# A change to a kernel

A Trainium2 kernel in Tile. Each change is traced through the code before it is run; then its result is given, and at the end why.

## The inputs

From the reference program:

~~~python
D_MODEL = 1024
BATCH = 1
SEQ = 512
DEPTH = 1
HEAD_DIM = 64
NSA_HEADS = 8
NSA_KV = 2
SWA_HEADS = 8
SWA_KV = 1
CMP_STRIDE = 16
CMP_LEN = 2 * CMP_STRIDE
CMP_HIDDEN = 256
SEL_LEN = 64
SEL_TOPN = 16
SEL_LOCAL = 2
NSA_WINDOW = 512
SWA_WINDOW = 128
Q_BLOCK = 128
D_FF = 2816
ROPE_THETA = 10000.0
RMS_EPS = 1e-6
FFN_HALF = 0.5
NEG_INF = -1e30
FORCE = 1e9
NSA_Q_W = NSA_HEADS * HEAD_DIM
NSA_KV_W = NSA_KV * HEAD_DIM
NSA_GATE_W = 3 * NSA_HEADS
SWA_Q_W = SWA_HEADS * HEAD_DIM
SWA_KV_W = SWA_KV * HEAD_DIM
IN_WIDTHS = (NSA_Q_W, NSA_KV_W, NSA_KV_W, NSA_KV_W, NSA_KV_W, NSA_KV_W, NSA_KV_W, NSA_GATE_W,
             SWA_Q_W, SWA_KV_W, SWA_KV_W, D_MODEL, D_MODEL)
kernel_name = 'hybrid_nsa_swa_sink_macaron'
_drawn_inputs = setup_inputs
def setup_inputs(seed: int = 0) -> dict:
    key = jax.random.key(seed)
    ks = jax.random.split(key, 24)
    f32 = jnp.float32
    def w(k, shape, fan_in):
        return jax.random.normal(k, shape, f32) * fan_in ** -0.5
    def gain(k, shape):
        return 1.0 + 0.02 * jax.random.normal(k, shape, f32)
    w_in_width = sum(IN_WIDTHS)
    return {
        'x': jax.random.normal(ks[0], (BATCH, SEQ, D_MODEL), f32),
        'positions': jnp.broadcast_to(jnp.arange(SEQ, dtype=jnp.int32), (BATCH, SEQ)),
        'norm_ffn1': gain(ks[1], (DEPTH, D_MODEL)),
        'ffn1_gate': w(ks[2], (DEPTH, D_MODEL, D_FF), D_MODEL),
        'ffn1_up': w(ks[3], (DEPTH, D_MODEL, D_FF), D_MODEL),
        'ffn1_down': w(ks[4], (DEPTH, D_FF, D_MODEL), D_FF),
        'norm_mix': gain(ks[5], (DEPTH, D_MODEL)),
        'w_in': w(ks[6], (DEPTH, D_MODEL, w_in_width), D_MODEL),
        'cmp_pe_k': 0.1 * jax.random.normal(ks[7], (DEPTH, CMP_LEN, HEAD_DIM), f32),
        'cmp_k_w1': w(ks[8], (DEPTH, CMP_LEN * HEAD_DIM, CMP_HIDDEN), CMP_LEN * HEAD_DIM),
        'cmp_k_w2': w(ks[9], (DEPTH, CMP_HIDDEN, HEAD_DIM), CMP_HIDDEN),
        'cmp_pe_v': 0.1 * jax.random.normal(ks[10], (DEPTH, CMP_LEN, HEAD_DIM), f32),
        'cmp_v_w1': w(ks[11], (DEPTH, CMP_LEN * HEAD_DIM, CMP_HIDDEN), CMP_LEN * HEAD_DIM),
        'cmp_v_w2': w(ks[12], (DEPTH, CMP_HIDDEN, HEAD_DIM), CMP_HIDDEN),
        'swa_sinks': jax.random.normal(ks[13], (DEPTH, SWA_HEADS), f32),
        'w_branch_a': w(ks[14], (DEPTH, NSA_Q_W, D_MODEL), NSA_Q_W),
        'w_branch_b': w(ks[15], (DEPTH, SWA_Q_W, D_MODEL), SWA_Q_W),
        'w_out': w(ks[16], (DEPTH, D_MODEL, D_MODEL), D_MODEL),
        'norm_ffn2': gain(ks[17], (DEPTH, D_MODEL)),
        'ffn2_gate': w(ks[18], (DEPTH, D_MODEL, D_FF), D_MODEL),
        'ffn2_up': w(ks[19], (DEPTH, D_MODEL, D_FF), D_MODEL),
        'ffn2_down': w(ks[20], (DEPTH, D_FF, D_MODEL), D_FF),
        'norm_final': gain(ks[21], (D_MODEL,)),
    }
def setup_inputs(seed=0):
    import zlib
    import numpy as np
    out = dict(_drawn_inputs(seed))
    spreads = {}
    factors = {'norm_ffn1': 6.123,
     'norm_mix': 8.0,
     'cmp_pe_k': 8.0,
     'cmp_pe_v': 21.508,
     'swa_sinks': 64.0,
     'norm_ffn2': 7.318,
     'norm_final': 7.504}
    for name, (base, spread) in spreads.items():
        noise = np.random.default_rng([zlib.crc32(name.encode()), seed]).standard_normal(out[name].shape)
        drawn = base * np.exp(spread * noise) if base else spread * noise
        out[name] = jnp.asarray(drawn.astype(out[name].dtype))
    for name, factor in factors.items():
        out[name] = (out[name] * factor).astype(out[name].dtype)
    return out
~~~

## The kernel

This version passes the check below. Parts that the changes do not touch are left out, as marked.

~~~python
import math
from contextlib import ExitStack
from itertools import chain
import concourse.bass as bass
import concourse.tile as tile
from concourse import mybir
from concourse._compat import with_exitstack
F32 = mybir.dt.float32
F32R = mybir.dt.float32r
I32 = mybir.dt.int32
AF = mybir.ActivationFunctionType
OP = mybir.AluOpType
AX = mybir.AxisListType
S = 512
D = 1024
KD = D // 128
DFF = 2816
NF = DFF // 128
EPS = 1e-6
THIRDS = ((0, 8), (8, 16), (16, 22))
# ... lines 21 to 26 stand in the diff
TWO_PI = 2 * math.pi
MAGIC = 1.5 * 2.0 ** 23
def parts(x):
    out = []
    for _ in range(3):
# ... lines 32 to 39 left out
def f32(ap):
    return ap.bitcast(F32)
class Weights:
    SLOTS = 4
    AHEAD = 2
    RAW = 4
    def __init__(self, tc, ctx):
        self.nc = tc.nc
        self.raw_pool = ctx.enter_context(tc.tile_pool(name="wraw", bufs=self.RAW))
        pool = ctx.enter_context(tc.tile_pool(name="wring", bufs=1))
        self.hi = pool.tile([128, self.SLOTS, 8, 128], F32R, name="whi")
        self.lo = pool.tile([128, self.SLOTS, 8, 128], F32R, name="wlo")
        self.blocks = []
# ... lines 53 to 58 stand in the diff
        while len(self.raw) <= n and len(self.raw) < len(self.blocks):
            ap, nk, ncol = self.blocks[len(self.raw)]
            t = self.raw_pool.tile([128, 8, 128], F32, name="raw")
            self.nc.sync.dma_start(t[:, :nk, :ncol], ap)
            self.raw.append(t)
    def prep(self, n):
        nc = self.nc
        while self.prepped <= n and self.prepped < len(self.blocks):
            i = self.prepped
            self.load(i + self.RAW - 1)
            _, nk, ncol = self.blocks[i]
            src = self.raw[i][:, :nk, :ncol]
# ... lines 71 to 77 stand in the diff
        self.prep(i + self.AHEAD)
        self.pos += 1
        s = i % self.SLOTS
        return self.hi[:, s], self.lo[:, s]
    def next_pair(self):
        i = self.pos
        assert i % 2 == 0
        self.prep(i + 1 + self.AHEAD)
        self.pos += 2
        s = i % self.SLOTS
        return self.hi[:, s:s + 2], self.lo[:, s:s + 2]
def flat(t):
    return t.rearrange("p a b -> p (a b)")
def dram(ap, offset, pattern):
    return bass.AP(tensor=ap.tensor, offset=ap.offset + offset, ap=pattern)
def cols(w, width, r0, nk, c0, n):
    return dram(w, r0 * width + c0, [[width, 128], [128 * width, nk], [1, n]])
# ... lines 95 to 98 left out
    def add(self, *gens):
        self.queue.extend(gens)
# ... lines 101 to 110 left out
    def until(self, n):
        while len(self.queue) > n:
            for _ in self.queue.pop(0):
                pass
@with_exitstack
def layer(ctx, tc, a, out, dbg=None):
    nc = tc.nc
    tensor, scalar, vector, gpsimd = nc.tensor, nc.scalar, nc.vector, nc.gpsimd
    const = ctx.enter_context(tc.tile_pool(name="const", bufs=1))
    main = ctx.enter_context(tc.tile_pool(name="main", bufs=1))
    psum = ctx.enter_context(tc.tile_pool(name="psum", bufs=2, space=bass.MemoryType.PSUM))
    W = Weights(tc, ctx)
# ... lines 123 to 132 stand in the diff
        tensor.matmul(out, lhsT, rhs, start=start, stop=stop)
# ... lines 134 to 142 stand in the diff
                W.plan(cols(a[f"ffn{n}_down"], D, f0 * 128, f1 - f0, d * 128, 128), f1 - f0)
    def plan_in(c0, n):
# ... lines 145 to 151 stand in the diff
    for n in ("cmp_k_w1", "cmp_v_w1"):
# ... lines 153 to 160 stand in the diff
        W.plan(cols(a["w_branch_a"], D, 0, 4, d * 128, 128), 4)
    for d in range(KD):
        plan_in(C_GA + d * 128, 128)
        plan_in(C_GB + d * 128, 128)
# ... lines 165 to 169 left out
    uh = main.tile([128, KD, S], F32R, name="uh")
    ul = main.tile([128, KD, S], F32R, name="ul")
    G = main.tile([128, 16, S], F32R, name="G")
# ... lines 173 to 178 stand in the diff
    vector.memset(mhalf, -0.5)
    gpsimd.affine_select(ident, ones, pattern=[[-1, 128]], compare_op=OP.is_equal, fill=0.0, base=0,
                         channel_multiplier=1)
# ... lines 182 to 187 left out
    tkc = const.tile([128, 4, 64], F32, name="tkc")
    tks = const.tile([128, 4, 64], F32, name="tks")
# ... lines 190 to 192 left out
    sink = const.tile([128, 2, 8], F32, name="sink")
    mask_n = const.tile([128, 512], F32, name="mask_n")
    mask_s = const.tile([128, 256], F32, name="mask_s")
    mask_c = const.tile([128, 4, 32], F32, name="mask_c")
    seen = const.tile([128, 1], F32, name="seen")
    fold = const.tile([128, 192], F32, name="fold")
    s2, fold_e, fold_o = fold[:, 64:128], fold[:, 64:192], fold[:, 0:128]
    def build_masks():
# ... lines 201 to 208 left out
        gpsimd.memset(mask_c, 0.0)
        gpsimd.affine_select(mask_c, mask_c, pattern=[[128, 4], [-16, 32]], compare_op=OP.is_ge, fill=BIG,
                             base=-31, channel_multiplier=1)
# ... lines 212 to 219 stand in the diff
        pc = p.tile([128, 1], I32, name="pc")
        vector.memset(pc, 0)
# ... lines 222 to 229 left out
        vector.tensor_tensor(ang, p5[:, :, None].to_broadcast([128, 5, 32]),
                             inv[:, None, :].to_broadcast([128, 5, 32]), op=OP.mult)
        def times_rounded(dst, src, by):
            vector.tensor_scalar(dst, src, by, MAGIC, op0=OP.mult, op1=OP.add)
# ... lines 234 to 252 stand in the diff
        vector.tensor_scalar(m, ang, -1.0, None, op0=OP.mult)
        vector.tensor_tensor(m, m, ang, op=OP.max)
        vector.tensor_scalar(m, m, -1.0, HALF_PI, op0=OP.mult, op1=OP.add)
        for c in (0, 32):
            scalar.activation(cos[:, :, c:c + 32], m, AF.Sin)
    def norm_in(d, norm):
        g = gains[:, norm, d:d + 1]
        scalar.activation(uh[:, d], h[:, d], AF.Identity, scale=g)
        vector.scalar_tensor_tensor(ul[:, d], h[:, d], g, f32(uh[:, d]), op0=OP.mult, op1=OP.subtract)
        square(d)
    def square(d):
# ... lines 264 to 270 stand in the diff
        ps = tbank()
        for t in range(4):
            mm(ps[:, 0, t:t + 1], sqacc[:, t * 128:(t + 1) * 128], ones[:, :1], True, True)
# ... lines 274 to 277 left out
        b = temp.tile([128, 4], F32, name="nb", bufs=1)
        vector.tensor_tensor(b, y, y, op=OP.mult)
        vector.tensor_tensor(b, b, v, op=OP.mult)
        vector.tensor_scalar(b, b, -0.5, 1.5, op0=OP.mult, op1=OP.add)
        col = temp.tile([128, 4], F32, name="rcol", bufs=1)
# ... lines 283 to 289 stand in the diff
        for t in range(4):
            mm(ps[:, t], ones, dg[:, t], True, True)
        scalar.copy(r_b, flat(ps))
    def mm3(ps, w, x, n):
        (wh, wl), (xh, xl) = w, x
        for k in range(n):
            mm(ps, wh[:, k], xh(k), k == 0, False)
            mm(ps, wh[:, k], xl(k), False, False)
# ... lines 298 to 323 stand in the diff
                vector.scalar_tensor_tensor(h[:, d], po, 0.5, h[:, d], op0=OP.mult, op1=OP.add)
                if third == 2:
                    after(d)
    with pool("temp1", 2) as temp, pool("start") as start:
# ... lines 328 to 330 left out
        for i, n in enumerate(("norm_ffn1", "norm_mix", "norm_ffn2", "norm_final")):
            nc.scalar.dma_start(rows[8 * i:8 * i + 8], dram(a[n], 0, [[128, 8], [1, 128]]))
# ... lines 333 to 358 stand in the diff
    with ExitStack() as mixing:
        temp = mixing.enter_context(pool("temp2"))
        qk = mixing.enter_context(pool("qk"))
        kv_stack = mixing.enter_context(ExitStack())
        kvp = kv_stack.enter_context(pool("kv"))
        ks_t = qk.tile([128, 2, S], F32R, name="ks_t")
        vs = qk.tile([128, 4, 128], F32R, name="vs")
        kc_t = qk.tile([128, 2, 64], F32R, name="kc_t")
        vc = qk.tile([32, 2, 128], F32R, name="vc")
        gate = qk.tile([128, 4, 24], F32, name="gate")
        nrow = qk.tile([128, 4], F32, name="nrow")
# ... lines 370 to 393 stand in the diff
                    for x in ("turn_a", "turn_b"))
            c = tc_[:, t0:t0 + nt, None, :].to_broadcast([128, nt, nh, 64])
            vector.tensor_tensor(o, src, c, op=OP.mult)
            for x, y in ((0, 32), (32, 0)):
                sn = ts_[:, t0:t0 + nt, None, x:x + 32].to_broadcast([128, nt, nh, 32])
                vector.tensor_tensor(b[..., x:x + 32], src[..., y:y + 32], sn, op=OP.mult)
            gpsimd.tensor_tensor(o, o, b, op=OP.add)
            return o
        def split_v(dst, src, t):
            scalar.activation(dst[..., 0:64], src, AF.Identity, scale=col[:, t:t + 1])
            vector.scalar_tensor_tensor(dst[..., 64:128], src, col[:, t:t + 1], f32(dst[..., 0:64]),
                                        op0=OP.mult, op1=OP.subtract)
        def twice(dst_h, dst_l, src, n):
            b = src[:, :, None, :].to_broadcast([src.shape[0], n, 2, 64])
            dh = dst_h.rearrange("p n (two d) -> p n two d", two=2)
            dl = dst_l.rearrange("p n (two d) -> p n two d", two=2)
            scalar.copy(dh, b)
            vector.tensor_tensor(dl, b, f32(dh), op=OP.subtract)
        def heads(ps, n=64):
            return ps.rearrange("p t (a d) -> p t a d", d=n)
        later = []
        def kv_done(ty, kd):
            def done(t0, ps):
                p = heads(ps)
                kk = rope(p[:, :, 0:2], t0, 2, 2, tkc, tks)
                for t in range(2):
                    twice(kd[:, t0 + t, :, 0], kd[:, t0 + t, :, 1], kk[:, t], 2)
                    split_v(v[:, ty, t0 + t], p[:, t, 2:4], t0 + t)
                if t0 == 2:
                    later.append(k_turn(ty, kd))
            return done
# ... lines 425 to 434 stand in the diff
                qq = rope(heads(ps), t0, 2, 4, tqc, tqs)
                ql = temp.tile([128, 2, 4, 128], F32R, name="ql")
                split(ql[..., 0:64], ql[..., 64:128], qq)
                later.append(q_turn(slot0 + t0, ql))
# ... lines 439 to 485 stand in the diff
            for g in range(2):
                ps = tbank()
# ... lines 488 to 534 left out
                    kb = cmp_p.tile([64, 64], F32, name="kb")
# ... lines 536 to 553 left out
        with pool("cmp", side="right") as cmp_p:
            kcv = cmp_p.tile([128, 4, 4, 128], F32, name="kcv")
            kd0 = G[:, 4:8].rearrange("p t (g n c) -> p t g n c", g=2, n=2)
            blk = [G[:, i:i + 4].rearrange("p n (j c) -> p (n j) c", c=128) for i in (8, 12)]
            def kcv_done(t0, ps):
                for t in range(2):
                    p = heads(ps)[:, t]
                    scalar.activation(kcv[:, t0 + t].rearrange("p a (two d) -> p a two d", two=2),
                                      p[:, :, None, :].to_broadcast([128, 4, 2, 64]), AF.Identity,
# ... lines 563 to 569 stand in the diff
            next(g)
            norm_rows(col)
            vector.tensor_scalar(nrow, col, -1.0, None, op0=OP.mult)
            rb = col[:, :, None].to_broadcast([128, 4, 64])
            for t_k, t_q, base in ((tkc, tqc, cos), (tks, tqs, sin)):
# ... lines 575 to 661 stand in the diff
            for i in range(4):
# ... lines 663 to 689 stand in the diff
                u.least = lambda hd, h0=u.h0: sink[:, 1, h0 + hd:h0 + hd + 1]
# ... lines 691 to 763 stand in the diff
            def ml(k):
                return pts[:, k] if k < 4 else more[:, k - 4]
            for d in range(KD):
# ... lines 767 to 781 left out
            for d in range(KD):
                ps = acc(False)
                mm3(ps, W.next(), m_in, KD)
                vector.tensor_tensor(h[:, d], ps, h[:, d], op=OP.add)
# ... lines 786 to 800 stand in the diff
                scalar.activation(o_t[:, t], o_t[:, t], AF.Identity, scale=col[:, t:t + 1])
            else:
                vector.tensor_scalar(o_t[:, t], o_t[:, t], col[:, t:t + 1], None, op0=OP.mult)
# ... lines 804 to 824 left out
~~~

## The check

Each version is built for the chip and then run in the instruction-level simulator with its race detector on. The run must end, and the outputs must be finite and agree with the reference within bounds. A version can fail by a data race, a semaphore race, a deadlock, NaN or inf, wrong values, a read of memory that it has not written, or a refusal by the build. The simulator fills memory that was never written with NaN and refuses most reads of bytes that still belong to an earlier tile. Tile gives a tile its slot at its first write; tiles of one tag take their slots in the order in which the code first writes them, while other ready work may be reordered; a deadlock over slots is found when the kernel is built.

## Change 1, to the kernel above

~~~diff
--- before.py
+++ after.py
@@ -21,6 +21,7 @@
 WIN = 3992
 C_Q, C_KC, C_SLC, C_WIN, C_GATE, C_SQ, C_SK, C_GA, C_GB = 0, 512, 768, 1024, 1280, 1304, 1816, 1944, 2968
 BIG = 1e30
+FILL = 0.6
 TOP = 3e38
 PI = 3.1415925
 HALF_PI = math.pi / 2
@@ -53,6 +54,7 @@
         self.raw = []
         self.prepped = 0
         self.pos = 0
+        self.low = tc.nc.vector
     def plan(self, ap, nk, nc=128):
         self.blocks.append((ap, nk, nc))
     def load(self, n):
@@ -71,7 +73,7 @@
             hi = self.hi[:, i % self.SLOTS, :nk, :ncol]
             lo = self.lo[:, i % self.SLOTS, :nk, :ncol]
             nc.scalar.copy(hi, src)
-            nc.vector.tensor_tensor(lo, src, f32(hi), op=OP.subtract)
+            self.low.tensor_tensor(lo, src, f32(hi), op=OP.subtract)
             self.prepped += 1
     def next(self):
         i = self.pos
@@ -123,10 +125,10 @@
     ctx.enter_context(tc.manual_schedule())
     turn = [0]
     def acc(filler=True):
-        turn[0] ^= 1
-        return psum.tile([128, 512], F32, name="acc" if filler or turn[0] else "o")
-    def tbank():
-        return psum.tile([128, 4, 128], F32, name="tp")
+        turn[0] += 1
+        return psum.tile([128, 512], F32, name="acc" if filler else ("acc", "o", "s")[turn[0] % 3])
+    def tbank(dtype=F32):
+        return psum.tile([128, 4, 128], dtype, name="tp")
     def pool(name, bufs=1, side="left"):
         return tc.tile_pool(name=name, bufs=bufs, side=side, reuse_waits="tile")
     def mm(out, lhsT, rhs, start, stop):
@@ -134,9 +136,9 @@
     def split(hi, lo, src):
         scalar.copy(hi, src)
         vector.tensor_tensor(lo, src, f32(hi), op=OP.subtract)
-    def plan_ffn(n):
+    def plan_ffn(n, begun=0):
         for f0, f1 in THIRDS:
-            for f in range(f0, f1):
+            for f in range(max(f0, begun), f1):
                 for w in ("gate", "up"):
                     W.plan(cols(a[f"ffn{n}_{w}"], DFF, 0, KD, f * 128, 128), KD)
             for d in range(KD):
@@ -145,7 +147,7 @@
         for c in range(c0, c0 + n, 128):
             m = min(128, c0 + n - c)
             W.plan(cols(a["w_in"], WIN, 0, KD, c, m), KD, m)
-    plan_ffn(1)
+    plan_ffn(1, 2)
     plan_in(C_KC, 256)
     plan_in(C_SLC, 256)
     plan_in(C_WIN, 256)
@@ -153,8 +155,8 @@
         for r in range(2):
             for c in range(2):
                 W.plan(cols(a[n], 256, r * 1024, 8, c * 128, 128), 8)
-    plan_in(C_GATE, 24)
     plan_in(C_SK, 128)
+    plan_in(C_GATE, 128)
     plan_in(C_Q, 512)
     plan_in(C_SQ, 512)
     for d in range(KD):
@@ -173,6 +175,7 @@
     sqacc = main.tile([128, S], F32, name="sqacc")
     r_b = main.tile([128, S], F32, name="r_b")
     ident = const.tile([128, 128], F32, name="ident")
+    ident_r = const.tile([128, 128], F32R, name="ident_r")
     ones = const.tile([128, 128], F32, name="ones")
     mhalf = const.tile([128, 4], F32, name="mhalf")
     vector.memset(ones, 1.0)
@@ -212,8 +215,6 @@
         gpsimd.affine_select(seen, ones[:, :1], pattern=[[0, 1]], compare_op=OP.is_ge, fill=0.0, base=-31,
                              channel_multiplier=1)
         gpsimd.memset(fold, 0.0)
-        vector.tensor_copy(fold[0:64, 64:128], ident[0:64, 0:64])
-        vector.tensor_copy(fold[64:128, 64:128], ident[64:128, 64:128])
     def rope_tables(p):
         inv = p.tile([128, 32], F32, name="inv")
         nc.scalar.dma_start(inv, dram(a["inv_freq"], 0, [[0, 128], [1, 32]]))
@@ -234,19 +235,24 @@
             vector.tensor_scalar(dst, dst, MAGIC, None, op0=OP.subtract)
         def less(dst, f, part, src):
             vector.scalar_tensor_tensor(dst, f, -part, src, op0=OP.mult, op1=OP.add)
+        yield
         times_rounded(n, ang, 1.0 / 65536)
         less(ang, n, 65536.0, ang)
         times_rounded(k, ang, 1.0 / TWO_PI)
         times_rounded(q, n, WRAP / TWO_PI)
+        yield
         for part in TWO_PI_PARTS:
             less(ang, k, part, ang)
+        yield
         for part, c in zip(TWO_PI_PARTS, WRAP_PARTS):
             vector.tensor_scalar(m, n, c, None, op0=OP.mult)
             less(m, q, part, m)
             vector.tensor_tensor(ang, ang, m, op=OP.add)
+            yield
         times_rounded(w, ang, 1.0 / TWO_PI)
         for part in TWO_PI_PARTS:
             less(ang, w, part, ang)
+        yield
         vector.tensor_scalar(ang, ang, PI, -PI, op0=OP.min, op1=OP.max)
         scalar.activation(sin[:, :, 0:32], ang, AF.Sin, scale=-1.0)
         scalar.activation(sin[:, :, 32:64], ang, AF.Sin)
@@ -264,7 +270,7 @@
         if d == 0:
             gpsimd.tensor_tensor(sqacc, h[:, d], h[:, d], op=OP.mult)
         else:
-            sq = temp.tile([128, S], F32, name="sq", bufs=1)
+            sq = temp.tile([128, S], F32, name="turn_a", bufs=1)
             gpsimd.tensor_tensor(sq, h[:, d], h[:, d], op=OP.mult)
             gpsimd.tensor_tensor(sqacc, sqacc, sq, op=OP.add)
     def norm_col():
@@ -283,7 +289,7 @@
         vector.tensor_tensor(col, y, b, op=OP.mult)
         return col
     def norm_rows(col):
-        dg = temp.tile([128, S], F32, name="sq", bufs=1).rearrange("p (t c) -> p t c", t=4)
+        dg = sqacc.rearrange("p (t c) -> p t c", t=4)
         for t in range(4):
             vector.tensor_scalar(dg[:, t], ident, col[:, t:t + 1], None, op0=OP.mult)
         ps = tbank()
@@ -298,26 +304,32 @@
             mm(ps, wl[:, k], xh(k), False, k == n - 1)
     u_in = (lambda k: uh[:, k]), (lambda k: ul[:, k])
     g_in = (lambda k: G[:, k]), (lambda k: G[:, 8 + k])
-    def ffn(after):
+    def swiglu(pg, pu, j):
+        z = temp.tile([128, S], F32, name="z")
+        vector.tensor_tensor(z, pg, r_b, op=OP.mult)
+        s = temp.tile([128, S], F32, name="s")
+        scalar.activation(s, z, AF.Silu)
+        t = temp.tile([128, S], F32, name="t")
+        vector.tensor_tensor(t, pu, r_b, op=OP.mult)
+        g = temp.tile([128, S], F32, name="g")
+        vector.tensor_tensor(g, s, t, op=OP.mult)
+        split(G[:, j], G[:, 8 + j], g)
+    def ffn(after, begun=(), side=None):
         for third, (f0, f1) in enumerate(THIRDS):
-            for f in range(f0, f1):
+            for f in range(f0 + (len(begun) if f0 == 0 else 0), f1):
                 pg = acc(False)
                 mm3(pg, W.next(), u_in, KD)
-                if f == 0:
+                if f == len(begun):
                     col = norm_col()
                 pu = acc(False)
                 mm3(pu, W.next(), u_in, KD)
-                if f == 0:
+                if f == len(begun):
                     norm_rows(col)
-                z = temp.tile([128, S], F32, name="z")
-                vector.tensor_tensor(z, pg, r_b, op=OP.mult)
-                s = temp.tile([128, S], F32, name="s")
-                scalar.activation(s, z, AF.Silu)
-                t = temp.tile([128, S], F32, name="t")
-                vector.tensor_tensor(t, pu, r_b, op=OP.mult)
-                g = temp.tile([128, S], F32, name="g")
-                vector.tensor_tensor(g, s, t, op=OP.mult)
-                split(G[:, f - f0], G[:, 8 + f - f0], g)
+                    for j, b in enumerate(begun):
+                        swiglu(*b, j)
+                swiglu(pg, pu, f - f0)
+                if side is not None:
+                    next(side, None)
             for d in range(KD):
                 po = acc(False)
                 mm3(po, W.next(), g_in, f1 - f0)
@@ -333,26 +345,60 @@
         for i, n in enumerate(("cmp_pe_k", "cmp_pe_v")):
             nc.scalar.dma_start(rows[32 + 16 * i:48 + 16 * i], dram(a[n], 0, [[128, 16], [1, 128]]))
         nc.scalar.dma_start(posi[64:68], dram(a["positions"], 0, [[128, 4], [1, 128]]))
+        w_in0 = start.tile([128, KD, 2, 256], F32, name="w_in0")
         for c in range(4):
             nc.sync.dma_start(x[:, :, c * 256:(c + 1) * 256],
                               dram(a["x"], c * 256, [[D, 128], [128 * D, 4], [1, 256]]))
+            for i, n in enumerate(("ffn1_gate", "ffn1_up")):
+                nc.sync.dma_start(w_in0[:, 2 * c:2 * c + 2, i], cols(a[n], DFF, c * 256, 2, 0, 256))
         for i, n in enumerate(("cmp_k_w2", "cmp_v_w2")):
             nc.scalar.dma_start(w2[:, i], dram(a[n], 0, [[64, 128], [128 * 64, 2], [1, 64]]))
         nc.scalar.dma_start(sink[:, 0], dram(a["swa_sinks"], 0, [[0, 128], [1, 8]]))
         vector.tensor_copy(rows[64:68], posi[64:68])
+        vector.tensor_copy(ident_r, ident)
         ps = tbank()
         tensor.transpose(ps[:, 0, :68], rows[:68], ident[:68, :68])
         vector.tensor_copy(cols_c, ps[:, 0, :68])
-        vector.tensor_scalar(sink[:, 1], sink[:, 0], -1.0, None, op0=OP.mult)
-        for d in range(KD):
+        begun = [[acc(False) for _ in range(2)] for _ in range(2)]
+        def x_in(d):
             ps = tbank()
             for t in range(4):
                 tensor.transpose(ps[:, t], x[:, t, d * 128:(d + 1) * 128], ident)
             vector.tensor_copy(h[:, d], flat(ps))
             norm_in(d, 0)
-        build_masks()
-        rope_tables(start)
-        ffn(lambda d: norm_in(d, 1))
+            src = w_in0[:, d].rearrange("p m (f c) -> p f m c", f=2)
+            hi, lo = (w[:, :, d].rearrange("p (f m) c -> p f m c", f=2) for w in (W.hi, W.lo))
+            scalar.copy(hi, src)
+            vector.tensor_tensor(lo, src, f32(hi), op=OP.subtract)
+        def begin(f, m, k):
+            s = 2 * f + m
+            mm(begun[f][m], W.hi[:, s, k], uh[:, k], k == 0, False)
+            mm(begun[f][m], W.hi[:, s, k], ul[:, k], False, False)
+            mm(begun[f][m], W.lo[:, s, k], uh[:, k], False, k == KD - 1)
+        x_in(0)
+        for d in range(KD):
+            if d + 1 < KD:
+                x_in(d + 1)
+            if d < KD - 2:
+                for f in range(2):
+                    for m in range(2):
+                        begin(f, m, d)
+        W.load(2)
+        for f in range(2):
+            for m in range(2):
+                for d in (KD - 2, KD - 1):
+                    begin(f, m, d)
+        def side_work():
+            for _ in range(2):
+                yield
+            build_masks()
+            yield
+            vector.tensor_scalar(sink[:, 1], sink[:, 0], -1.0, None, op0=OP.mult)
+            vector.tensor_copy(fold[0:64, 64:128], ident[0:64, 0:64])
+            vector.tensor_copy(fold[64:128, 64:128], ident[64:128, 64:128])
+            yield
+            yield from rope_tables(start)
+        ffn(lambda d: norm_in(d, 1), begun, side_work())
     if dbg == 1:
         nc.sync.dma_start(out, h)
         return
@@ -370,24 +416,19 @@
         k_t = kvp.tile([128, 2, 2, 2, S], F32R, name="k_t")
         v = kvp.tile([128, 2, 4, 2, 128], F32R, name="v")
         col = None
-        def project(n, done):
-            pair = n == 256
-            hi, lo = W.next_pair() if pair else W.next()
-            for t0 in range(0, 4, 2 if pair else 4):
-                ps = acc()
-                view = ps.rearrange("p (t c) -> p t c", c=256 if pair else 128)
-                for t in range(t0, t0 + (2 if pair else 4)):
-                    o = view[:, t - t0, :n]
-                    ts = slice(t * 128, t * 128 + 128)
+        def project(done):
+            hi, lo = W.next_pair()
+            for t0 in (0, 2):
+                ps = acc().rearrange("p (t c) -> p t c", t=2)
+                for t in range(2):
+                    ts = slice((t0 + t) * 128, (t0 + t) * 128 + 128)
                     for k in range(KD):
-                        wh = hi[:, :, k] if pair else hi[:, k, :n]
-                        wl = lo[:, :, k] if pair else lo[:, k, :n]
-                        mm(o, uh[:, k, ts], wh, k == 0, False)
-                        mm(o, uh[:, k, ts], wl, False, False)
-                        mm(o, ul[:, k, ts], wh, False, k == KD - 1)
+                        mm(ps[:, t], uh[:, k, ts], hi[:, :, k], k == 0, False)
+                        mm(ps[:, t], uh[:, k, ts], lo[:, :, k], False, False)
+                        mm(ps[:, t], ul[:, k, ts], hi[:, :, k], False, k == KD - 1)
                         if k % 2:
-                            yield 6 * max(n, 64) / 2400
-                done(t0, view)
+                            yield 0.65
+                done(t0, ps)
         def rope(src, t0, nt, nh, tc_, ts_):
             n = nt * nh * 64
             o, b = (temp.tile([128, S], F32, name=x)[:, :n].rearrange("p (t a d) -> p t a d", t=nt, a=nh)
@@ -425,10 +466,10 @@
         def k_turn(ty, kd):
             for g in range(2):
                 for part in range(2):
-                    ps = tbank()
+                    ps = tbank(F32R)
                     for t in range(4):
-                        tensor.transpose(ps[:, t], f32(kd[:, t, g, part]), ident)
-                    (scalar.copy if part else vector.tensor_copy)(k_t[:, ty, g, part], flat(ps))
+                        tensor.transpose(ps[:, t], kd[:, t, g, part], ident_r)
+                    (scalar.copy if part else vector.tensor_copy)(k_t[:, ty, g, part], f32(flat(ps)))
                     yield 0.25
         def q_done(slot0):
             def done(t0, ps):
@@ -439,47 +480,46 @@
             return done
         def q_turn(slot, ql):
             for t in range(2):
-                ps = tbank()
+                ps = tbank(F32R)
                 for hd in range(4):
-                    tensor.transpose(ps[:, hd], f32(ql[:, t, hd]), ident)
-                scalar.copy(G[:, slot + t], flat(ps))
+                    tensor.transpose(ps[:, hd], ql[:, t, hd], ident_r)
+                scalar.copy(G[:, slot + t], f32(flat(ps)))
                 yield 0.25
-        def skv_done(t0, ps):
-            kk = rope(ps[:, :, None, 0:64], 0, 4, 1, tkc, tks)
-            kd = G[:, 2:4].rearrange("p n (t c) -> p n t c", t=4)
-            twice(kd[:, 0], kd[:, 1], kk[:, :, 0], 4)
-            for t in range(4):
-                split_v(vs[:, t:t + 1], ps[:, t:t + 1, 64:128], t)
-            def turn():
-                for part in range(2):
-                    p = tbank()
-                    for t in range(4):
-                        tensor.transpose(p[:, t], f32(kd[:, part, t]), ident)
-                    (scalar.copy if part else vector.tensor_copy)(ks_t[:, part], flat(p))
-                    yield 0.25
-            later.append(turn())
-        def gate_done(t0, ps):
-            for t in range(4):
-                scalar.activation(gate[:, t], ps[:, t, 0:24], AF.Exp, scale=nrow[:, t:t + 1])
-            vector.tensor_scalar(gate, gate, 1.0, None, op0=OP.add)
-            vector.reciprocal(gate, gate)
+        sk_dup = G[:, 2:4].rearrange("p n (t c) -> p n t c", t=4)
+        def skv_gate_done(t0, ps):
+            ts = slice(t0, t0 + 2)
+            kk = rope(ps[:, :, None, 0:64], t0, 2, 1, tkc, tks)
+            twice(sk_dup[:, 0, ts], sk_dup[:, 1, ts], kk[:, :, 0], 2)
+            for t in range(2):
+                split_v(vs[:, t0 + t:t0 + t + 1], ps[:, t:t + 1, 64:128], t0 + t)
+                scalar.activation(gate[:, t0 + t], ps[:, t, 128:152], AF.Exp, scale=nrow[:, t0 + t:t0 + t + 1])
+            if t0 == 2:
+                vector.tensor_scalar(gate, gate, 1.0, None, op0=OP.add)
+                vector.reciprocal(gate, gate)
+                later.append(sk_turn())
+        def sk_turn():
+            for part in range(2):
+                p = tbank(F32R)
+                for t in range(4):
+                    tensor.transpose(p[:, t], sk_dup[:, part, t], ident_r)
+                (scalar.copy if part else vector.tensor_copy)(ks_t[:, part], f32(flat(p)))
+                yield 0.25
         def run(*gens):
             for g in gens:
                 for _ in g:
                     pass
-        def with_later(g):
-            todo, later[:] = list(later), []
-            for n, us in enumerate(g):
+        def woven(g, wait=3):
+            n = 0
+            for us in g:
                 yield us
-                if n >= 2:
-                    while todo:
-                        try:
-                            yield next(todo[0])
-                            break
-                        except StopIteration:
-                            todo.pop(0)
-            for x in todo:
-                yield from x
+                n = n + 1 if later else 0
+                if n > wait:
+                    yield from later.pop(0)
+                    n = wait - 1
+        def filler(g):
+            yield from woven(g)
+            while later:
+                yield from later.pop(0)
         def compress_in(ix, kcv, blk):
             full = cmp_p.tile([128, 16, 64], F32, name="blk_f")
             vector.memset(full[:, :, 31:64:32], 0.0)
@@ -563,7 +603,7 @@
                                       scale=col[:, t0 + t:t0 + t + 1])
                 if t0 == 2:
                     later.extend((compress_in(0, kcv, blk[0]), compress_in(1, kcv, blk[1])))
-            g = project(256, kcv_done)
+            g = project(kcv_done)
             for _ in range(3):
                 next(g)
             col = norm_col()
@@ -575,87 +615,21 @@
                 vector.tensor_tensor(t_k, base[:, :4], rb, op=OP.mult)
                 vector.tensor_scalar(t_q, t_k, -0.125, None, op0=OP.mult)
             run(g)
-            run(with_later(project(256, kv_done(0, kd0))))
-            run(with_later(project(256, kv_done(1, kd0))))
-            run(with_later(compress(0, blk[0])))
-            run(with_later(compress(1, blk[1])))
-            run(with_later(project(24, gate_done)))
-            run(with_later(project(128, skv_done)))
-            run(with_later(project(256, q_done(0))))
+            run(woven(project(kv_done(0, kd0))))
+            run(woven(project(kv_done(1, kd0))))
+            run(woven(compress(0, blk[0])))
+            run(woven(compress(1, blk[1])))
+            run(woven(project(skv_gate_done)))
+            run(woven(project(q_done(0))))
             run(*later)
             later.clear()
-        fill = Filler()
-        def filler(g):
-            yield from g
-            while later:
-                yield from later.pop(0)
-        fill.add(filler(project(256, q_done(4))), filler(project(256, q_done(8))))
         att_stack = mixing.enter_context(ExitStack())
         att = att_stack.enter_context(pool("att", side="right"))
+        pt_bufs = [(G[:, 12], G[:, 13]), (G[:, 14], G[:, 15])]
         pt_turn = [0]
-        pt_bufs = [[(G[:, 12], G[:, 13]), (G[:, 14], G[:, 15])]]
         class Unit:
-            pass
-        def unit_scores(u, hd):
-            q = G[:, u.slot, hd * 128:hd * 128 + 128]
-            ps = psum.tile([128, 512], F32, name="s")
-            for part in range(2):
-                mm(ps[:, :u.n], q, u.k(part), part == 0, part == 1)
-            vector.tensor_tensor_reduce(ps[:, :u.n], ps[:, :u.n], u.mask, 1.0, u.least(hd), OP.add, OP.min,
-                                        u.m[:, hd:hd + 1])
-            scalar.activation(u.p[:, hd, :u.n], ps[:, :u.n], AF.Exp, bias=u.m[:, hd:hd + 1], scale=-1.0,
-                              accum_out=u.sum[:, hd:hd + 1])
-        def cmp_scores(u):
-            ps = psum.tile([128, 512], F32, name="s")
-            view = ps[:, :128].rearrange("p (a c) -> p a c", a=4)
-            for hd in range(4):
-                for part in range(2):
-                    mm(view[:, hd], G[:, u.slot, hd * 128:hd * 128 + 128], u.k(part), part == 0, part == 1)
-            sm = att.tile([128, 4, 32], F32, name="sm")
-            vector.tensor_tensor(sm, view, mask_c[:, u.i, None, :].to_broadcast([128, 4, 32]), op=OP.add)
-            vector.tensor_reduce(u.m, sm, AX.X, OP.min)
-            for hd in range(4):
-                scalar.activation(u.p[:, hd], sm[:, hd], AF.Exp, bias=u.m[:, hd:hd + 1], scale=-1.0,
-                                  accum_out=u.sum[:, hd:hd + 1])
-        def unit_weights(u):
-            c = att.tile([128, 4], F32, name="c", bufs=2)
-            if u.ty == "s":
-                e = att.tile([128, 4], F32, name="e")
-                vector.tensor_tensor(e, u.m, sink[:, 0, u.h0:u.h0 + 4], op=OP.add)
-                scalar.activation(e, e, AF.Exp)
-                vector.tensor_tensor(u.sum, u.sum, e, op=OP.add)
-            vector.reciprocal(c, u.sum)
-            if u.ty != "s":
-                vector.tensor_tensor(c, c, u.gate, op=OP.mult)
-            if u.ty == 2:
-                if u.i == 0:
-                    vector.tensor_scalar(c, c, seen, None, op0=OP.mult)
-                vector.tensor_tensor(u.p, u.p, c[:, :, None].to_broadcast([128, 4, 32]), op=OP.mult)
-            else:
-                for hd in range(4):
-                    gpsimd.tensor_scalar(u.p[:, hd, :u.n], u.p[:, hd, :u.n], c[:, hd:hd + 1], 1.0, op0=OP.mult,
-                                         op1=OP.mult)
-        def unit_turn(u, kb):
-            n = 32 if u.ty == 2 else 128
-            ps = tbank()
-            for hd in range(4):
-                tensor.transpose(ps[:n, hd], u.p[:, hd, kb * n:kb * n + n], ident)
-            pt_turn[0] ^= 1
-            ph, pl = pt_bufs[0][pt_turn[0]]
-            split(ph[:n], pl[:n], flat(ps)[:n])
-            return ph[:n], pl[:n]
-        def unit_values(u, kb, p):
-            first, last = kb == 0 and u.first, kb == u.nb - 1 and u.last
-            mm(u.o.ps, u.v(kb), p[0], first, False)
-            mm(u.o.ps, u.v(kb), p[1], False, last)
-        def output(u):
-            xs = att.tile([128, 2, 2, 128], F32, name="xs")
-            scalar.copy(xs.rearrange("p a b c -> p (a b c)"), u.o.ps)
-            ps = tbank()
-            mm(ps[:, 0:2], fold_e, xs[:, :, 0], True, False)
-            mm(ps[:, 0:2], fold_o, xs[:, :, 1], False, True)
-            o = flat(ps)[:, 0:256]
-            split(G[:, u.slot, 0:256], G[:, u.slot, 256:512], o)
+            begun = scored = ready = False
+            turned = 0
         class Out:
             ps = None
         def nsa_units(g):
@@ -663,27 +637,27 @@
                 o = Out()
                 for ty in (0, 1, 2):
                     u = Unit()
-                    u.ty, u.i, u.slot, u.o = ty, i, 4 * g + i, o
+                    u.ty, u.i, u.slot, u.o, u.after = ty, i, 4 * g + i, o, None
                     u.first, u.last = ty == 0, ty == 2
+                    branch = (1, 2, 0)[ty]
+                    u.gate = gate[:, i, branch * 8 + g * 4:branch * 8 + g * 4 + 4]
                     if ty == 2:
                         u.n, u.nb = 32, 1
-                        u.k = lambda part: kc_t[:, part, g * 32:g * 32 + 32]
-                        u.v = lambda kb: vc[:, g]
+                        u.k = lambda part, g=g: kc_t[:, part, g * 32:g * 32 + 32]
+                        u.v = lambda kb, g=g: vc[:, g]
                     else:
                         u.n, u.nb = 128 * (i + 1), i + 1
                         u.mask = mask_n[:, 384 - 128 * i:]
                         u.least = lambda hd: TOP
-                        u.k = lambda part, ty=ty, n=u.n: k_t[:, ty, g, part, :n]
-                        u.v = lambda kb, ty=ty: v[:, ty, kb, g]
-                    branch = (1, 2, 0)[ty]
-                    u.gate = gate[:, i, branch * 8 + g * 4:branch * 8 + g * 4 + 4]
+                        u.k = lambda part, ty=ty, g=g, n=u.n: k_t[:, ty, g, part, :n]
+                        u.v = lambda kb, ty=ty, g=g: v[:, ty, kb, g]
                     yield u
         def swa_units(half):
             for i in range(4):
                 u = Unit()
-                u.ty, u.i, u.slot, u.o, u.h0 = "s", i, 8 + 4 * half + i, Out(), 4 * half
+                k0 = max(i - 1, 0)
+                u.ty, u.i, u.slot, u.o, u.h0, u.after = 3, i, 8 + 4 * half + i, Out(), 4 * half, None
                 u.first = u.last = True
-                k0 = max(i - 1, 0)
                 u.nb = i + 1 - k0
                 u.n = 128 * u.nb
                 u.mask = mask_s[:, 256 - u.n:]
@@ -691,73 +665,159 @@
                 u.k = lambda part, k0=k0, n=u.n: ks_t[:, part, k0 * 128:k0 * 128 + n]
                 u.v = lambda kb, k0=k0: vs[:, k0 + kb]
                 yield u
+        def scores(u, hs):
+            ps = psum.tile([128, 512], F32, name="s")
+            view = ps.rearrange("p (a c) -> p a c", c=u.n) if u.n in (128, 256) else ps[:, None, :u.n]
+            if u.ty == 2:
+                view = ps[:, :128].rearrange("p (a c) -> p a c", c=32)
+            for j, hd in enumerate(hs):
+                for part in range(2):
+                    mm(view[:, j], G[:, u.slot, hd * 128:hd * 128 + 128], u.k(part), part == 0, part == 1)
+            return view
+        def score_least(u, hs, view):
+            if u.ty == 2:
+                sm = att.tile([128, 4, 32], F32, name="sm")
+                vector.tensor_tensor(sm, view, mask_c[:, u.i, None, :].to_broadcast([128, 4, 32]), op=OP.add)
+                vector.tensor_reduce(u.m, sm, AX.X, OP.min)
+                return sm
+            for j, hd in enumerate(hs):
+                vector.tensor_tensor_reduce(view[:, j], view[:, j], u.mask, 1.0, u.least(hd), OP.add, OP.min,
+                                            u.m[:, hd:hd + 1])
+            return view
+        def score_exp(u, hs, view):
+            for j, hd in enumerate(hs):
+                scalar.activation(u.p[:, hd, :u.n], view[:, j], AF.Exp, bias=u.m[:, hd:hd + 1], scale=-1.0,
+                                  accum_out=u.sum[:, hd:hd + 1])
+            if u.ty == 3:
+                h0 = slice(hs[0], hs[-1] + 1)
+                scalar.activation(u.e[:, h0], u.e[:, h0], AF.Exp)
+        def score_scale(u, hs):
+            h0 = slice(hs[0], hs[-1] + 1)
+            if u.ty == 3:
+                vector.tensor_tensor(u.sum[:, h0], u.sum[:, h0], u.e[:, h0], op=OP.add)
+            vector.reciprocal(u.c[:, h0], u.sum[:, h0])
+            if u.ty < 3:
+                vector.tensor_tensor(u.c[:, h0], u.c[:, h0], u.gate[:, h0], op=OP.mult)
+            if u.ty == 2:
+                if u.i == 0:
+                    vector.tensor_scalar(u.c, u.c, seen, None, op0=OP.mult)
+                vector.tensor_tensor(u.p, u.p, u.c[:, :, None].to_broadcast([128, 4, 32]), op=OP.mult)
+                return
+            for hd in hs:
+                gpsimd.tensor_scalar(u.p[:, hd, :u.n], u.p[:, hd, :u.n], u.c[:, hd:hd + 1], 1.0, op0=OP.mult,
+                                     op1=OP.mult)
+        def output(u):
+            up = att.tile([64, 2, 2, 128], F32, name="up")
+            o = att.tile([128, 2, 128], F32, name="osum")
+            x = u.o.ps.rearrange("p (a b c) -> p a b c", a=2, b=2)
+            scalar.copy(up.rearrange("p a b c -> p (a b c)"), u.o.ps[64:128])
+            for odd in range(2):
+                vector.tensor_tensor(o[odd * 64:odd * 64 + 64], x[0:64, :, odd], up[:, :, odd], op=OP.add)
+            split(G[:, u.slot, 0:256], G[:, u.slot, 256:512], flat(o))
+            if u.after is not None:
+                u.after()
         def attend(units, us):
-            cur = None
-            for nxt in chain(units, (None,)):
-                if nxt is not None:
-                    nxt.m = att.tile([128, 4], F32, name="m4", bufs=2)
-                    nxt.sum = att.tile([128, 4], F32, name="sum4", bufs=2)
-                    if nxt.ty == 2:
-                        nxt.p = att.tile([128, 4, 32], F32, name="pc")
-                    else:
-                        nxt.p = att.tile([128, 4, S], F32, name="p", bufs=2)
-                if cur is not None and cur.first:
-                    cur.o.ps = psum.tile([128, 512], F32, name="o")
-                steps = max(0 if nxt is None else 1 if nxt.ty == 2 else 4, 0 if cur is None else cur.nb)
-                turned = None
-                for st in range(steps + 1):
-                    if nxt is not None:
-                        if nxt.ty == 2:
-                            if st == 0:
-                                cmp_scores(nxt)
-                        elif st < 4:
-                            unit_scores(nxt, st)
-                    done = turned
-                    turned = None
-                    if cur is not None and st < cur.nb:
-                        turned = unit_turn(cur, st)
-                    if done is not None:
-                        unit_values(cur, st - 1, done)
-                    fill(us)
-                if nxt is not None:
-                    unit_weights(nxt)
-                if cur is not None and cur.last:
-                    output(cur)
-                cur = nxt
-        def nsa_all():
-            yield from nsa_units(0)
-            fill.until(1)
-            yield from nsa_units(1)
-        attend(nsa_all(), 0.5)
-        fill.until(0)
-        kv_stack.close()
-        abp = mixing.enter_context(pool("branch"))
-        am = abp.tile([128, KD, S], F32, name="am")
-        pts = abp.tile([128, 4, S], F32R, name="pts")
-        pt_bufs[0] = [(pts[:, 0], pts[:, 1]), (pts[:, 2], pts[:, 3])]
+            units = list(units)
+            s_ops = []
+            for n, u in enumerate(units):
+                per = 4 if u.n <= 128 else 2 if u.n <= 256 else 1
+                s_ops += [(n, list(range(x, x + per))) for x in range(0, 4, per)]
+            t_ops = [(n, kb) for n, u in enumerate(units) for kb in range(u.nb)]
+            exps, lows, values = [], [], []
+            while s_ops or t_ops or exps or lows or values:
+                now_values, values = values, []
+                for u, kb, p in now_values:
+                    if kb == 0 and u.first:
+                        u.o.ps = psum.tile([128, 512], F32, name="o")
+                    mm(u.o.ps, u.v(kb), p[0], kb == 0 and u.first, False)
+                    mm(u.o.ps, u.v(kb), p[1], False, kb == u.nb - 1 and u.last)
+                now_lows, lows = lows, []
+                for u, kb, ps, ph, pl in now_lows:
+                    vector.tensor_tensor(pl, ps, f32(ph), op=OP.subtract)
+                    values.append((u, kb, (ph, pl)))
+                now_exps, exps = exps, []
+                for x in now_exps:
+                    score_exp(*x)
+                fill(us)
+                turn = None
+                if t_ops and units[t_ops[0][0]].ready:
+                    n, kb = t_ops.pop(0)
+                    u = units[n]
+                    w = 32 if u.ty == 2 else 128
+                    ps = tbank()
+                    for hd in range(4):
+                        tensor.transpose(ps[:w, hd], u.p[:, hd, kb * w:kb * w + w], ident)
+                    turn = u, kb, flat(ps)[:w], w
+                score = None
+                if s_ops and (s_ops[0][0] < 2 or not t_ops or s_ops[0][0] <= t_ops[0][0] + 1):
+                    n, hs = s_ops.pop(0)
+                    u = units[n]
+                    if hs[0] == 0:
+                        if u.before is not None:
+                            u.before()
+                        u.m, u.sum, u.c, u.e = (att.tile([128, 4], F32, name=x, bufs=2) for x in ("m", "sum", "c", "e"))
+                        u.p = (att.tile([128, 4, 32], F32, name="pc") if u.ty == 2 else
+                               att.tile([128, 4, S], F32, name="p", bufs=2))
+                    score = u, hs, scores(u, hs)
+                if turn is not None:
+                    u, kb, ps, w = turn
+                    pt_turn[0] ^= 1
+                    ph, pl = (b[:w] for b in pt_bufs[pt_turn[0]])
+                    scalar.copy(ph, ps)
+                    lows.append((u, kb, ps, ph, pl))
+                if score is not None:
+                    u, hs, view = score
+                    view = score_least(u, hs, view)
+                    if u.ty == 3:
+                        h0 = slice(hs[0], hs[-1] + 1)
+                        vector.tensor_tensor(u.e[:, h0], u.m[:, h0],
+                                             sink[:, 0, u.h0 + hs[0]:u.h0 + hs[-1] + 1], op=OP.add)
+                    exps.append((u, hs, view))
+                for u, hs, _ in now_exps:
+                    score_scale(u, hs)
+                    u.ready = u.ready or hs[-1] == 3
+                for u, kb, _ in now_values:
+                    if kb == u.nb - 1 and u.last:
+                        output(u)
+        W.low = gpsimd
+        fill = Filler()
+        fill.add(filler(project(q_done(4))), filler(project(q_done(8))))
+        branch_pool = []
+        def nsa_done():
+            kv_stack.close()
+            abp = mixing.enter_context(pool("branch"))
+            am = abp.tile([128, KD, S], F32, name="am")
+            pts = abp.tile([128, 4, S], F32R, name="pts")
+            pt_bufs[:] = [(pts[:, 0], pts[:, 1]), (pts[:, 2], pts[:, 3])]
+            branch_pool.extend((am, pts))
+            fill.add(filler(project(q_done(12))), branch_a(am))
         def view(slot0, part):
             return lambda k: G[:, slot0 + 4 * (k // 2):slot0 + 4 * (k // 2) + 4,
                                part * 256 + k % 2 * 128:part * 256 + k % 2 * 128 + 128]
         a_in, b_in = (view(0, 0), view(0, 1)), (view(8, 0), view(8, 1))
-        def branch_a():
+        def branch_a(am):
             for d in range(KD):
-                w = W.next()
                 ps = acc()
                 o = ps.rearrange("p (t c) -> p t c", t=4)
-                (wh, wl), (xh, xl) = w, a_in
+                (wh, wl), (xh, xl) = W.next(), a_in
                 for k in range(4):
                     mm(o, wh[:, k], xh(k), k == 0, False)
                     mm(o, wh[:, k], xl(k), False, False)
                     mm(o, wl[:, k], xh(k), False, k == 3)
-                    yield 0.64
+                    yield 0.65
                 scalar.copy(am[:, d], ps)
-        def swa_all():
-            yield from swa_units(0)
-            fill.until(1)
-            yield from swa_units(1)
-        fill.add(filler(project(256, q_done(12))), branch_a())
-        attend(swa_all(), 0.5)
+        units = [[*nsa_units(0)], [*nsa_units(1)], [*swa_units(0)], [*swa_units(1)]]
+        for g in units:
+            for u in g:
+                u.before = None
+        units[1][0].before = lambda: fill.until(1)
+        units[2][0].before = lambda: fill.until(0)
+        units[3][0].before = lambda: fill.until(1)
+        units[1][-1].after = nsa_done
+        attend([u for g in units for u in g], FILL)
         fill.until(0)
+        W.low = vector
+        am, pts = branch_pool
         att_stack.close()
         with pool("merge", 2, side="right") as mp:
             more = mp.tile([128, 4, S], F32R, name="more", bufs=1)
@@ -786,15 +846,22 @@
                 norm_in(d, 2)
     with pool("temp3", 2) as temp, pool("end") as end:
         o_t = end.tile([128, 4, D], F32, name="o_t")
+        scaled = []
+        def turn_out():
+            d, hg = scaled.pop(0)
+            ps = tbank()
+            for t in range(4):
+                tensor.transpose(ps[:, t], hg[:, t * 128:(t + 1) * 128], ident)
+            scalar.copy(o_t[:, :, d * 128:(d + 1) * 128], ps)
         def last(d):
             square(d)
             hg = temp.tile([128, S], F32, name="hg")
             scalar.activation(hg, h[:, d], AF.Identity, scale=gains[:, 3, d:d + 1])
-            ps = tbank()
-            for t in range(4):
-                tensor.transpose(ps[:, t], hg[:, t * 128:(t + 1) * 128], ident)
-            scalar.copy(o_t[:, :, d * 128:(d + 1) * 128], ps)
+            scaled.append((d, hg))
+            if d:
+                turn_out()
         ffn(last)
+        turn_out()
         col = norm_col()
         for t in range(4):
             if t % 2:
~~~

### Trace

1. The diff, in order.
- `FILL`; `W.low` picks the engine for the low weight halves.
- `acc(False)` rotates tags acc/o/s; `tbank` takes a dtype.
- `plan_ffn(1, 2)` drops four weight blocks; gate becomes a 128-wide block after SK.
- `ident_r` is new; fold copies move; `rope_tables` becomes a generator.
- Tag `sq` becomes `turn_a`, and `norm_rows` builds `dg` in `sqacc`.
- `swiglu`, `begun`, `w_in0`, `x_in`, `begin` and `side_work` start FFN1 early.
- `project` takes pairs only; transposes become F32R; `woven` replaces `with_later`.
- `attend` is a software pipeline; `output` adds halves without matmuls; `nsa_done` swaps pools.
- `last` delays its transposes by one d.

2. Is the weight order still matched? FFN1 now plans 20·2 + 3·8 = 64 blocks. The three 256-wide inputs take 64–69, cmp 70–77, SK and gate 78–79, C_Q 80–83, C_SQ 84–87. Every `next_pair` position is even, so `assert i % 2 == 0` holds, and 78 % 4 = 2 gives slots 2:4. Consumption is kcv, kv, kv, compress twice, skv_gate, q0, q4, q8, q12, branch_a: the same order.

3. Do the early weights reach the right slots? `w_in0[:, 2*c:2*c+2, i]` gets rows c·256 onward, so all eight k are loaded. `p m (f c) -> p f m c` into `p (f m) c` puts f, m in slot 2f+m, and `begin` reads `s = 2 * f + m`. At d=0, x_in(1) precedes the k=0 matmuls; at d=5, x_in(6) precedes k=5; k=6,7 close each group. `W.load(2)` touches only raw tiles. The first `W.next()` overwrites slots 0–2 after those matmuls in program order, a tracked WAR.

4. PSUM: acc, o, s and tp times two are 8 banks. Begun turns 1–4 are o, s, acc, o, each group in its own bank. For f=2, pg is turn 5 (s) and pu turn 6 (acc), both second slots. Turn 7 wants o, whose first holder is read by `swiglu(*b, j)` already issued. No slot cycle there.

5. `sqacc` as `dg`: `norm_col` reads it before `norm_rows` overwrites it, and the next `square(0)` rewrites it whole. The last FFN calls only `norm_col` at its end. Closed.

6. Does `side_work` finish? It needs two nexts, two more for masks and sink/fold, then rope's yields: 1+1+1+4+1, and a final resume: 13. FFN1 offers 20. sin, cos, sink and fold are written before mixing reads them.

7. Space. In mixing, removed `sq` saves 2048 B; `ident_r` adds 512, `osum` 1024, the extra `e` 32; `up` equals `xs` at 2 KiB. Net −480 B. At start the new `w_in0` adds 16 KiB. W is 48, main about 84, const about 13.5, temp1 about 18, start about 37.5: near 201 KiB against about 208 in the Trainium skill's SBUF page. Some const lines are left out, but the margin exceeds 5 KiB.

8. `woven`: after kcv, two compress_in jobs run at yields 4 and 6 of kv project 0. k_turn(0) runs at yield 4 of kv project 1, while that project's first `done` writes `kd0` only after yield 8. sk_turn reads G 2:4 before q_turn, as the list is first-in first-out. `run(*later)` empties the remainder. No stale `kd0`.

9. F32R transposes: `tbank(F32R)` matches the operand dtype, values are already F32R, and output is 4 bytes wide. The gate is `ps[:, t, 128:152]`, the second block's first 24 columns; all 128 were loaded.

10. `output`: even heads land in o[0:64], odd in o[64:128], each x[0:64] + x[64:128], the same sum that fold_e and fold_o formed. Each vector add has one PSUM and one SBUF input, within the one-PSUM-input rule of the PSUM page. `scalar.copy` and the adds share a bank, but both accesses are tracked.

11. Pipeline slots. A turn in iteration k copies `ph`; k+1 writes `pl`; k+2 issues the values at its top, before that iteration's turn reuses the buffer. `p` and `m` have two slots: unit n is scored only when `t_ops` is at n−1, so n−2's transposes and scale are issued. `sm` and `s` are read at k+1 before new scores. For n=384, per=1 with `ps[:, None, :u.n]`; n=256 has two heads; 128 four. Each score group is complete before the next start flag in its bank.

12. Readiness of data: unit 12 calls `fill.until(1)` after at least 26 iterations at 0.6, about 15.6, against a q4 job of about 11.4; unit 24 similarly. Unit 28 calls it only some iterations after `nsa_done`, so q12 is truly drained there.

13. Suspicion: at unit 28's first score, unit 26's last turn has issued its transposes into a tp bank, while its `scalar.copy(ph, ps)` comes after `before()`. The drain issues four q_turn tp banks. Does the third tp tile wait for the held bank? Each q_turn issues its own `scalar.copy` before the next yield, so the other bank becomes free in turn. With slots taken from a free pool this proceeds; under strict alternation it would hang. No printed line imposes alternation.

14. Do old `pt_bufs` in G 12–15 collide with q12? With unit 24 turned at b, `nsa_done` falls at the end of b+1, and unit 24's value at b+2. Unit 25 turns after the swap. The drain comes at about b+5, so no value is pending on G 12–15. kv readers are all issued before `kv_stack.close()`, and `branch_a` starts after the last NSA split.

15. `last`: two hg slots hold d and d−1; the final `turn_out()` handles d=7.

16. Weighing: no certain fault appears. The riskiest access is the tp allocation inside `before()`, closed by q_turn's immediate `scalar.copy(G[:, slot + t], f32(flat(ps)))` if any free slot serves. The forecast is a pass, with a slot deadlock as the main alternative.

Verdict before the run: it passes the check (chance of passing: 66 in 100).

### Result

The version passed the check.

## Why change 1 passed

A near version deadlocked:

~~~text
DeadlockException: Deadlock detected!
Tile raw_4058 (needed by I-4059, InstDMACopy from kernel.py::64) is waiting for a slot of tag 'raw' (without tag= or offset=, a tile's tag is its name) of pool 'wraw' (bufs=4); all of that tag's slots are held by raw_3354, raw_3528, raw_3532, raw_4054.
Tile tp_4008 (needed by I-4009, InstMatmult from kernel.py::485) is waiting for a slot of tag 'tp' (without tag= or offset=, a tile's tag is its name) of pool 'psum' (bufs=2); all of that tag's slots are held by tp_3956, tp_4002.
[cut]
~~~

From that version to this one (the hunks that bear on the fault; 2 others are left out):

~~~diff
--- before.py
+++ after.py
@@ -737,4 +732,12 @@
                     mm(u.o.ps, u.v(kb), p[0], kb == 0 and u.first, False)
                     mm(u.o.ps, u.v(kb), p[1], False, kb == u.nb - 1 and u.last)
+                now_lows, lows = lows, []
+                for u, kb, ps, ph, pl in now_lows:
+                    vector.tensor_tensor(pl, ps, f32(ph), op=OP.subtract)
+                    values.append((u, kb, (ph, pl)))
+                now_exps, exps = exps, []
+                for x in now_exps:
+                    score_exp(*x)
+                fill(us)
                 turn = None
                 if t_ops and units[t_ops[0][0]].ready:
@@ -757,9 +760,4 @@
                                att.tile([128, 4, S], F32, name="p", bufs=2))
                     score = u, hs, scores(u, hs)
-                fill(us)
-                now_exps, exps = exps, []
-                for x in now_exps:
-                    score_exp(*x)
-                now_lows, lows = lows, []
                 if turn is not None:
                     u, kb, ps, w = turn
@@ -768,7 +766,4 @@
                     scalar.copy(ph, ps)
                     lows.append((u, kb, ps, ph, pl))
-                for u, kb, ps, ph, pl in now_lows:
-                    vector.tensor_tensor(pl, ps, f32(ph), op=OP.subtract)
-                    values.append((u, kb, (ph, pl)))
                 if score is not None:
                     u, hs, view = score
~~~

The tightest place is the `tp` tag, with two slots. `q_turn` takes a `tp` tile both from `fill(us)` and from `u.before()`, inside the `attend` iteration that also writes a turn's `tp` tile.

In the passing code, `vector.tensor_tensor(pl, ps, f32(ph), op=OP.subtract)`, the previous turn's last read of its bank, stands before `fill(us)`, and `fill(us)` stands before the new turn's transposes. So at `fill(us)` no turn holds a slot. At a `before()` drain one does, and each `q_turn` tile is copied out before the next is asked for.

In the near version `fill(us)` followed the new transposes, while the older subtract and the new `scalar.copy(ph, ps)` came later still. When two iterations in a row have a turn, a `q_turn` tile asked for there finds both slots held by tiles whose releasing reads are issued only after it. The message fits this only in part: `tp_4008` waits while `tp_3956` and `tp_4002` hold both slots. It does not name the code that wrote these two, but 4002 to 4008 is the spacing of two successive `q_turn` tiles (one tile, four transposes, one copy), so `tp_4002` is likely the `q_turn` tile before `tp_4008`, and `tp_3956` the older turn's. The `raw_4058` wait is likely downstream.

The rule comes from the message, the checker's slot order and the engine order that `tc.manual_schedule()` fixes: when all of a tag's slots are held, a tile needs at least one whose holder's last reader does not itself wait for that tile, directly or behind work written before it on its engine.

On a chip. No chip run of this version is shown, and a pass in the simulator leaves that open.

The trace in hindsight. The forecast was right. Step 13 came nearest: it found the one held `tp` bank at unit 28's drain and the copy that frees the other. It did not say why the other bank is free, namely that the older turn's subtract now stands earlier in the iteration, and no step tested `fill(us)` against the turn's banks. The pass settles the doubt of step 13, put in step 16 as "if any free slot serves": the drain with one bank held builds. Step 12 rests on the left-out `Filler` call; steps 6 and 7 rest partly on left-out constants and tiles.

To carry over. When a software pipeline calls filler work that takes tiles of the same tag, count the tiles written but not yet read for the last time at each call, drains included, and where they fill all of the tag's slots, check that the reads that free at least one of them do not wait, directly or, under `tc.manual_schedule()`, behind earlier work on their engine, for the tile asked for.
